# A change to a kernel

A Trainium2 kernel in raw Bass. Each change is traced through the code before it is run; then its result is given, and at the end why.

## The inputs

From the reference program:

~~~python
D_MODEL = 2048
BATCH = 1
SEQ = 256
DEPTH = 1
M_HEADS = 4
M_HEAD_DIM = 256
M_WIDTH = M_HEADS * M_HEAD_DIM
M_CHUNK = 64
M_CONV = 4
A_HEADS = 8
A_HEAD_DIM = 128
A_WIDTH = A_HEADS * A_HEAD_DIM
MOBA_BLOCK = 256
MOBA_TOPK = 3
Q_CHUNK = 16
REL_BUCKETS = 32
REL_MAX_DIST = 128
N_GROUPS = 4
EXP_PER_GROUP = 8
N_EXPERTS = N_GROUPS * EXP_PER_GROUP
TOP_K_IN_GROUP = 2
D_FF_EXPERT = 256
N_BRANCH = 2
RMS_EPS = 1e-6
LN_EPS = 1e-5
IN_COLS = 4 * M_WIDTH + 2 * M_HEADS + 3 * A_WIDTH + N_BRANCH * D_MODEL
kernel_name = 'hybrid_mlstm_moba_hmoe'
_drawn_inputs = setup_inputs
def setup_inputs(seed: int = 0) -> dict:
    key = jax.random.key(seed)
    ks = jax.random.split(key, 20)
    f32 = jnp.float32
    def nrm(k, shape, scale):
        return jax.random.normal(k, shape, f32) * scale
    i_bias = nrm(ks[4], (DEPTH, M_HEADS), 0.1)
    f_bias = jnp.linspace(3.0, 6.0, M_HEADS, dtype=f32)[None, :] + nrm(ks[5], (DEPTH, M_HEADS), 0.1)
    return {
        'x': nrm(ks[0], (BATCH, SEQ, D_MODEL), 1.0),
        'norm1_g': 1.0 + nrm(ks[1], (DEPTH, D_MODEL), 0.02),
        'w_in': nrm(ks[2], (DEPTH, D_MODEL, IN_COLS), D_MODEL ** -0.5),
        'conv_w': nrm(ks[3], (DEPTH, M_CONV, 2 * M_WIDTH), M_CONV ** -0.5),
        'if_bias': jnp.concatenate([i_bias, f_bias], axis=-1),
        'mnorm_g': 1.0 + nrm(ks[6], (DEPTH, M_WIDTH), 0.02),
        'w_branch_m': nrm(ks[7], (DEPTH, M_WIDTH, D_MODEL), M_WIDTH ** -0.5),
        'w_branch_a': nrm(ks[8], (DEPTH, A_WIDTH, D_MODEL), A_WIDTH ** -0.5),
        'w_out': nrm(ks[9], (DEPTH, D_MODEL, D_MODEL), D_MODEL ** -0.5),
        'rel_bias': nrm(ks[10], (REL_BUCKETS, A_HEADS), 0.5),
        'norm2_g': 1.0 + nrm(ks[11], (DEPTH, D_MODEL), 0.02),
        'w_grp': nrm(ks[12], (DEPTH, D_MODEL, N_GROUPS), D_MODEL ** -0.5),
        'b_grp': nrm(ks[13], (DEPTH, N_GROUPS), 0.01),
        'w_exp': nrm(ks[14], (DEPTH, D_MODEL, N_EXPERTS), D_MODEL ** -0.5),
        'b_exp': nrm(ks[15], (DEPTH, N_EXPERTS), 0.01),
        'w1': nrm(ks[16], (DEPTH, N_EXPERTS, D_MODEL, D_FF_EXPERT), D_MODEL ** -0.5),
        'w3': nrm(ks[17], (DEPTH, N_EXPERTS, D_MODEL, D_FF_EXPERT), D_MODEL ** -0.5),
        'w2': nrm(ks[18], (DEPTH, N_EXPERTS, D_FF_EXPERT, D_MODEL), D_FF_EXPERT ** -0.5),
        'final_g': 1.0 + nrm(ks[19], (D_MODEL,), 0.02),
    }
def setup_inputs(seed=0):
    import zlib
    import numpy as np
    out = dict(_drawn_inputs(seed))
    spreads = {}
    factors = {'mnorm_g': 3.285, 'b_grp': 4.928, 'b_exp': 11.581, 'final_g': 8.509, 'norm2_g': 2.76}
    for name, (base, spread) in spreads.items():
        noise = np.random.default_rng([zlib.crc32(name.encode()), seed]).standard_normal(out[name].shape)
        drawn = base * np.exp(spread * noise) if base else spread * noise
        out[name] = __import__('jax').numpy.asarray(drawn.astype(out[name].dtype))
    for name, factor in factors.items():
        out[name] = (out[name] * factor).astype(out[name].dtype)
    return out
~~~

## The kernel

This version passes the check below. Parts that the changes do not touch are left out, as marked.

~~~python
from contextlib import ExitStack, contextmanager
import numpy as np
import concourse.bass as bass
from concourse import mybir
F32 = mybir.dt.float32
F32R = mybir.dt.float32r
I32 = mybir.dt.int32
ALU = mybir.AluOpType
ACT = mybir.ActivationFunctionType
AX = mybir.AxisListType
ds = bass.ds
P = 128
T = 256
TT = T // P
D = 2048
DC = D // P
# ... lines 17 to 22 left out
GROUPS, PER_GROUP = 4, 8
EXPERTS = GROUPS * PER_GROUP
FF = 256
FC = FF // P
# ... lines 27 to 32 left out
COL_GATES = COL_VA + A_WIDTH
UNIT = 256
HALF_K = DC // 2
RAW = 4
# ... lines 37 to 43 stand in the diff
UNITS_VO = 2 * M_WIDTH // UNIT
UNITS_VA = A_WIDTH // UNIT
UNITS_GATES = 2 * D // UNIT
UNITS_BRANCH = D // UNIT
# ... lines 48 to 56 left out
SLOTS = 64
PAIRS = 2 * T
CHUNKS = T // SLOTS
GROUPS_OUT = TT * D // 512
N_PAIRS = EXPERTS // 2
PARTS = 4
PART_K = DC // 2
REV = 384
G1_ROW, CONV_ROW, MN_ROW = 0, DC, DC + CONV * DC
G2_ROW = MN_ROW + M_WIDTH // P
PARAM_ROWS = G2_ROW + DC
# ... lines 68 to 78 left out
class Steps:
    def __init__(self, eng, sem):
        self.eng, self.sem, self.n, self.loops = eng, sem, 0, []
    def done(self, ins):
        ins.then_inc(self.sem, 1)
        self.n += 1
        value = self.n
        for i, per in self.loops:
            value = i * per + value
        self.eng.wait_ge(self.sem, value)
    @contextmanager
    def loop(self, start, end, per):
        entered = self.n
        with self.eng.Fori(start, end) as i:
# ... lines 93 to 97 left out
        self.n = entered + (end - start) * per
def layer(nc, x, norm1_g, w_in, conv_w, if_bias, mnorm_g, w_branch_m, w_branch_a, w_out, rel_bias,
          norm2_g, w_grp, b_grp, w_exp, b_exp, w1, w3, w2, final_g, onehot, out):
    ctx = ExitStack()
    with ctx:
        place = {"at": 2048, "end": 229 * 1000}
        def sb(name, shape, dt=F32, at=None):
            size = int(np.prod(shape[1:])) * 4
            where = place["at"] if at is None else at
            if at is None:
                place["at"] += (size + 31) // 32 * 32
            assert where + size <= place["end"], (name, where + size)
            return nc.alloc_sbuf_tensor_at(name, shape, dt, offset=where)
        def sem(name):
            return ctx.enter_context(nc.semaphore(name))
        KB = 1024
        AT_TOK = place["at"]
        AT_ACT = AT_TOK + 24 * KB
        AT_WRAW = AT_ACT + 32 * KB
        AT_WSPLIT = AT_WRAW + 32 * KB
        AT_GATES = AT_WSPLIT + 32 * KB
# ... lines 119 to 122 left out
        act_split = sb("act_split", [P, DC, 2, T], F32R, at=AT_ACT)
        wraw = sb("wraw", [P, RAW, HALF_K, UNIT], at=AT_WRAW)
        wsplit = sb("wsplit", [P, 2, HALF_K, 2, UNIT], F32R, at=AT_WSPLIT)
        gates = sb("gates", [P, 2 * DC, T], at=AT_GATES)
        xin = sb("xin", [P, TT, D], at=AT_GATES)
        qk = sb("qk", [P, 32, T], at=AT_QK)
        br_split = sb("br_split", [P, DC, 2, T], F32R, at=AT_QK)
        x2 = sb("x2", [P, TT, D], at=AT_TOK)
        xg = sb("xg", [P, DC, PAIRS + SLOTS], at=AT_TOK + 16 * KB)
        w13 = [sb("w13_a", [P, 2, DC, FF], at=AT_GATES), sb("w13_b", [P, 2, DC, FF], at=AT_WRAW)]
        AT_W2 = (place["end"] - 16 * KB) // 32 * 32
# ... lines 134 to 143 left out
        before = sb("before", [P, P])
# ... lines 145 to 193 left out
        iota_s = sb("iota_s", [P, PAIRS], at=AT_PHASE)
        fold_r = sb("fold_r", [P, GROUPS + EXPERTS], at=AT_CONV + 6400)
        lgT = sb("lgT", [P, T], at=AT_CONV + 6656)
        place["at"] = AT_PHASE + 2 * KB + 256
        brt = sb("brt", [P, GROUPS + EXPERTS])
        sq2 = sb("sq2", [P, TT, UNITS_OUT])
        lr = sb("lr", [P, TT, GROUPS + EXPERTS])
        iota_e = sb("iota_e", [P, EXPERTS])
        AT_HID = place["at"]
        place["at"] += 2 * KB
        iota_c = sb("iota_c", [P, CHUNKS, SLOTS])
        assert place["at"] - 3 * KB - 256 < AT_CONV, "what is written while w_out streams"
        rt = sb("rt", [P, 5, TT, EXPERTS])
        sc = sb("sc", [P, 12, TT])
        table = sb("table", [P, 2, EXPERTS])
        oh = sb("oh", [P, TT, 2, EXPERTS])
        mk = sb("mk", [P, TT, EXPERTS], F32R)
        wt = sb("wt", [P, TT, EXPERTS])
        rank = sb("rank", [P, TT, EXPERTS])
# ... lines 213 to 215 left out
        pos = sb("pos", [P, TT, EXPERTS])
        starts = sb("starts", [P, EXPERTS, CHUNKS])
        starts_i = sb("starts_i", [1, EXPERTS, CHUNKS], I32)
        most_i = sb("most_i", [1, 1], I32)
        AT_SEL = place["at"]
        sel = sb("sel", [P, TT, PAIRS], F32R)
        rms_diag = sb("rms_diag", [P, TT, P])
        assert place["at"] <= AT_W2
        xe = [sb("xe_a", [P, DC, SLOTS], at=AT_QK), sb("xe_b", [P, DC, SLOTS], at=AT_QK + 4 * KB)]
        xe_first = sb("xe_first", [P, DC, SLOTS], at=AT_TOK + 52 * KB)
# ... lines 226 to 240 left out
        ps = ctx.enter_context(nc.psum_tensor("ps", [P, 8, 512], F32))
        rev_dram = nc.dram_tensor("rev_dram", (A_HEADS, REV), F32, kind="Internal").ap()
        x_loaded = [sem("x_loaded_0"), sem("x_loaded_1")]
        par_loaded, late_loaded = sem("par_loaded"), sem("late_params_loaded")
        ident_ready, consts = sem("ident_ready"), sem("consts_ready")
        raw_loaded = [sem(f"raw_loaded{i}") for i in range(RAW)]
        rounded, split, used, acc_free = sem("rounded"), sem("split"), sem("used"), sem("acc_free")
        dve_s, pool_s = sem("dve_step"), sem("pool_step")
        squares, normed, turned, hi_ready, bank_free = (sem(n) for n in (
            "squares", "normed", "turned", "hi_ready", "bank_free"))
        param_turned, param_ready, wif_hi, wif_ready = (sem(n) for n in (
            "param_turned", "param_ready", "wif_hi", "wif_ready"))
        rev_summed, rev_ready, rev_stored, flip_loaded = (sem(n) for n in (
            "rev_summed", "rev_ready", "rev_stored", "bias_loaded"))
        conv_ready, conv_sig, first_tap, silu_done = (sem(n) for n in (
            "conv_ready", "conv_sigmoid", "first_tap", "silu_done"))
        if_products, if_copied, if_summed, absf_ready, expf_ready, onef_ready, lnf_ready, ls_ready, cum_summed, aa_ready = (
 sem(n) for n in ("if_products", "if_copied", "if_summed", "absf_ready", "expf_ready", "onef_ready", "lnf_ready",
                             "ls_ready", "cum_summed", "aa_ready"))
        aa_turned, aaT_ready, aa_spread, negM_ready, negM_turned, negMT_ready, mt_ready, expm_ready = (
            sem(n) for n in ("aa_turned", "aaT_ready", "aa_spread", "negM_ready", "negM_turned",
                             "negMT_ready", "mt_ready", "expm_ready"))
        o_ready, staged = sem("o_sigmoid_ready"), sem("staged")
        logits, scores, decay_arg, decay_exp = (sem(n) for n in (
            "logits_summed", "scores_summed", "decay_arg", "decay_exp"))
        negmax, prob_exp, prob_ready, scored_ready = (sem(n) for n in (
            "negmax_ready", "prob_exp", "prob_ready", "scored_ready"))
        prob_turned, num_summed, probT_ready, hm_ready, ha_summed, hm_turned, br_hi, br_lo = (
            sem(n) for n in ("prob_turned", "num_summed", "probT_ready", "hm_ready", "ha_summed",
                             "hm_turned", "branch_hi", "branch_lo"))
        root_go, root_done, gate_sig, y_sum, y_hi, y_ready = (sem(n) for n in (
            "root_go", "root_done", "gate_sigmoid", "y_sum", "y_hi", "y_ready"))
        x2_loaded, x2_ready, moe_par, iotas = (sem(n) for n in (
            "x2_loaded", "x2_ready", "expert_params_loaded", "iotas_ready"))
        squares2, x2_turned, x2T_ready, routed, wrt_ready = (sem(n) for n in (
            "squares2", "x2_turned", "x2T_ready", "router_summed", "router_weights_ready"))
        x2hi_ready, x2lo_ready = sem("x2hi_ready"), sem("x2lo_ready")
        lg_summed, lg_ready = sem("logits_by_expert_summed"), sem("logits_by_expert_copied")
        gexp_go, gexp_done, mk_ready, rank_summed, sel_ready, xg_summed, xg_act, xg_dve, tab_ready = (
            sem(n) for n in ("group_exp_go", "group_exp_done", "chosen_ready", "rank_summed",
                             "selection_ready", "gathered", "gathered_even", "gathered_odd",
                             "table_ready"))
        w13_loaded = [[sem(f"{w}_loaded_{h}") for h in ("first", "second")] for w in ("w1", "w3")]
        w2_loaded = [sem(f"w2_loaded{slot}") for slot in range(2)]
        w2_last = [sem(f"w2_last_piece{n}_loaded") for n in range(4)]
        xe_ready, h_parts, sg_ready, hid_ready, hid_turned, hidT_ready, y_summed, ys_ready = (
            sem(n) for n in ("xe_ready", "hidden_parts", "hidden_sigmoid", "hid_ready", "hid_turned",
                             "hidT_ready", "ye_summed", "ye_ready"))
        rms_diag_ready, rms_summed, rank_read, x2_whole, x2_final, sel_first, w3_last = (sem(n) for n in (
            "rms_diag_ready", "rms_row_summed", "ranks_and_rms_row_read", "x2_whole", "x2_final", "first_choice_marked",
# ... lines 291 to 296 stand in the diff
        out_right = [sem("out_right_0"), sem("out_right_1")]
        dve_x = sem("dve_expert_step")
        win_v = w_in.rearrange("(h k p) n -> p h k n", h=2, p=P)
        wout_v = w_out.rearrange("(h k p) n -> p h k n", h=2, p=P)
# ... lines 301 to 304 left out
        w1_v = w1.rearrange("e (p c) f -> p e c f", c=DC)
        w3_v = w3.rearrange("e (p c) f -> p e c f", c=DC)
# ... lines 307 to 309 left out
        def halves_sum(bank):
            return bank.rearrange("p (a n) -> p n a", a=2)
        tail_groups = [(0, 0), (1, 0), (0, 1), (1, 1), (0, 2), (1, 2), (0, 3), (1, 3)]
        tail_banks = (6, 7, 0, 1)
# ... lines 314 to 320 stand in the diff
            with eng.If(most < SLOTS + 1):
                experts(1)
            with eng.Else():
                experts(CHUNKS)
            eng.end_ifs()
        @contextmanager
        def passes(eng, chunks, steps=None, per=0):
            if chunks == 1:
                yield 0
            elif steps is None:
                with eng.Fori(0, chunks) as c:
                    yield c
            else:
                with steps.loop(0, chunks, per) as c:
# ... lines 335 to 337 left out
        def _(sp):
            for t in range(TT):
                sp.dma_start(xin[:, t], x_v[:, t]).then_inc(x_loaded[t], 16)
            def load(slot, src, half):
                if half is not None:
                    sp.wait_ge(split, half + (1 - RAW))
                sp.dma_start(wraw[:, slot], src).then_inc(raw_loaded[slot], 16)
            def pair(col, half):
                for q in range(PAIR_HALVES):
                    load(q, win_v[:, q % 2, :, ds(col + (q // 2) * UNIT, UNIT)],
                         None if half is None else half + q)
            def pairs(start, units, col, unit):
                with sp.Fori(start, units // 2) as i:
                    pair(i * (2 * UNIT) + col, i * PAIR_HALVES + 2 * unit)
            pair(COL_QK, None)
            sp.dma_start(wif_raw[:], w_in[:, COL_IF:COL_QA].rearrange("(k p) n -> p k n", p=P)).then_inc(late_loaded, 16)
            sp.dma_start(ifb[:], if_bias.partition_broadcast(P)).then_inc(late_loaded, 16)
            sp.dma_start(relb[:], rel_bias).then_inc(late_loaded, 16)
            sp.dma_start(onehot_s[:], onehot).then_inc(late_loaded, 16)
            sp.dma_start(g2T[:], norm2_g.rearrange("(p c) -> p c", c=DC)).then_inc(late_loaded, 16)
            pairs(1, UNITS_QK, COL_QK, 0)
            sp.wait_ge(rev_ready, 1)
            sp.dma_start(rev_dram, rev[:]).then_inc(rev_stored, 16)
            sp.wait_ge(rev_stored, 16)
            for h in range(A_HEADS):
                sp.dma_start(bias_at[:, h], bass.AP(tensor=rev_dram.tensor, offset=h * REV + 1,
# ... lines 364 to 368 left out
            with sp.Fori(0, UNITS_BRANCH // 2) as i:
# ... lines 370 to 372 left out
            sp.wait_ge(br_lo, M_HEADS + 1)
            sp.dma_start(x2[:], x_v).then_inc(x2_loaded, 16)
            for q in range(PAIR_HALVES):
                load(q, wout_v[:, q // 2, :, (q % 2) * UNIT:(q % 2 + 1) * UNIT], 2 * UNIT_OUT + q)
            with sp.Fori(1, UNITS_OUT // 2) as i:
# ... lines 378 to 380 left out
            def load_part(b, e, part):
                w, h = divmod(part, 2)
                load_steps(b, e, w, h * PART_K, (h + 1) * PART_K, w13_loaded[w][h])
            def load_steps(b, e, w, first, end, loaded):
                sp.dma_start(w13[b][:, w, first:end], (w1_v, w3_v)[w][:, e, first:end]).then_inc(loaded, 16)
            def load_rows(slot, b, e):
                sp.dma_start(w2s[slot][b][:], w2_v[:, e]).then_inc(w2_loaded[slot], 16)
            sp.wait_ge(y_ready, UNITS_BRANCH + 1)
            for part in range(PARTS):
                load_part(0, 0, part)
            load_rows(0, 0, 0)
            for part in range(PARTS):
                sp.wait_ge(split, HALVES - 3 + part)
                load_part(1, 1, part)
            sp.wait_ge(used, HALVES - 1)
            load_rows(0, 1, 1)
            sp.wait_ge(used, HALVES)
            load_rows(1, 1, 3)
            sp.wait_ge(routed, 1)
            sp.wait_ge(x2lo_ready, UNITS_OUT)
            load_rows(1, 0, 2)
            def experts(chunks):
                def parts_done(i, part):
                    sp.wait_ge(h_parts, (i - 1) * (PARTS * chunks) + (PARTS * (chunks - 1) + part + 2))
                def next_hidden(i):
                    for w, w_v in enumerate((w1_v, w3_v)):
                        parts_done(i, 2 * w + 1)
                        for b in range(2):
                            sp.dma_start(w13[b][:, w], w_v[:, ds(i * 2 + b, 1)]).then_inc(w13_loaded[w][0], 16)
                def rows_free(i):
                    sp.wait_ge(y_summed, (i - 2) * (4 * chunks) + (4 * chunks + 1))
                def next_rows(i, slot):
# ... lines 413 to 422 stand in the diff
                    next_rows(i + 1, (i + 1) % 2)
                next_hidden(HALF_LEAD - 1)
                for i in range(HALF_LEAD, NO_LEAD):
                    rows_free(i)
# ... lines 427 to 429 left out
                with sp.Fori(NO_LEAD // 2, N_PAIRS // 2 - 1) as j:
# ... lines 431 to 433 left out
                for part in range(PARTS):
                    parts_done(LAST - 1, part)
                    for b in range(2):
                        load_part(b, 2 * (LAST - 1) + b, part)
                next_rows(LAST - 1, 0)
                for part in range(PARTS - 1):
                    parts_done(LAST, part)
                    for b in range(2):
                        load_part(b, 2 * LAST + b, part)
                parts_done(LAST, PARTS - 1)
                for first, loaded in ((DC // 2, w13_loaded[1][1]), (DC * 3 // 4, w3_last)):
                    for b in range(2):
                        load_steps(b, 2 * LAST + b, 1, first, first + DC // 4, loaded)
                rows_free(LAST)
                for n in range(4):
                    cols = slice(n * 512, (n + 1) * 512)
                    for b in range(2):
                        sp.dma_start(w2s[1][b][:, :, cols], w2_v[:, 2 * LAST + b, :, cols]).then_inc(w2_last[n], 16)
                load_final_g(chunks)
            def load_final_g(chunks):
                sp.wait_ge(xe_ready, EXPERTS * chunks)
                sp.dma_start(fin_g[:], final_g.partition_broadcast(P)).then_inc(fing_loaded, 16)
            by_most(sp, experts)
            for h in range(2):
                for t in (1, 0):
                    cols = slice(h * (D // 2), (h + 1) * (D // 2))
                    sp.wait_ge((out_left, out_right)[h][t], h + 1)
                    sp.dma_start(out_v[:, t, cols], fin[:, t, cols]).then_inc(out_stored, 16)
            sp.wait_ge(out_stored, 16 * 2 * TT)
        @block.gpsimd
        def _(pool):
            steps = Steps(pool, pool_s)
            for primed in (silu_done, hm_turned, ha_summed, br_lo, y_sum, y_ready, x2_ready, h_parts,
# ... lines 467 to 505 left out
            pool.iota(iota_e[:], pattern=[[1, EXPERTS]], base=-SLOTS, channel_multiplier=0,
                      allow_small_or_imprecise_dtypes=True)
            pool.iota(iota_s[:], pattern=[[1, PAIRS]], base=0, channel_multiplier=0,
                      allow_small_or_imprecise_dtypes=True).then_inc(iotas, 1)
            root(22, TT, M_HEADS + 3)
# ... lines 511 to 516 stand in the diff
                cols = slice(n * 512, (n + 1) * 512)
                pool.tensor_tensor(x2g[:, t, cols], x2[:, t, cols], fin_g[:, cols], ALU.mult).then_inc(x2g_ready, 1)
            root(42, TT, M_HEADS + 4)
        @block.scalar
        def _(act):
# ... lines 522 to 529 left out
            def round_half(q, turn, half):
                act.wait_ge(raw_loaded[q % RAW], turn)
                if half is not None:
# ... lines 533 to 538 left out
            for g in range(DC // 2):
                if g % (DC // 4) == 0:
                    round_half(g // (DC // 4), 16, None)
# ... lines 542 to 636 left out
            act.dma_start(wrt[:, :, GROUPS:GROUPS + EXPERTS], w_exp.rearrange("(c p) n -> p c n", p=P)).then_inc(moe_par, 16)
# ... lines 638 to 642 left out
            def out_unit(i, u, end=False):
                n = i * 2 + u
                cols = ds(i * (2 * UNIT) + u * UNIT, UNIT)
                if not (end and u == 1):
# ... lines 647 to 649 left out
                if not end:
                    round_one(UNIT_OUT, 2 * u + 4, i)
                act.wait_ge(x2_ready, n + 2)
                if end and u == 1:
                    x2T_copy(u, n)
                act.activation(x2hi[:, :, cols], x2u[:, u], ACT.Copy).then_inc(x2hi_ready, 1)
                if end and u == 1:
# ... lines 657 to 667 left out
            out_unit(UNITS_OUT // 2 - 1, 0, end=True)
            out_unit(UNITS_OUT // 2 - 1, 1, end=True)
            act.wait_ge(gexp_go, 1)
            for t in range(TT):
                last = act.activation(rt[:, 4, t, 0:GROUPS], lr[:, t, 0:GROUPS], ACT.Exp, bias=sc[:, 1, t:t + 1],
                                      accum_out=sc[:, 2, t:t + 1])
            last.then_inc(gexp_done, 1)
            act.wait_ge(gexp_go, 2)
            act.activation(sc[:, 6], sc[:, 5], ACT.Exp).then_inc(gexp_done, 1)
            for c in range(0, DC, 2):
                act.wait_ge(xg_summed, c + 1)
                act.activation(xg[:, c, 0:PAIRS], ps[:, gather_bank(c)], ACT.Copy, scale=g2T[:, c:c + 1]).then_inc(xg_act, 1)
            def silu_and_turn(s):
                act.wait_ge(h_parts, s * PARTS + 3)
                act.wait_ge(slots_ready, s + 2)
                act.wait_ge(hid_ready, s + 1)
                act.activation(sg[:], ps[:, 0, 0:FF], ACT.Sigmoid, scale=slot_rms[:, 0:1]).then_inc(sg_ready, 1)
                act.wait_ge(hid_turned, s + 2)
                act.wait_ge(y_summed, s * 4 + 1)
# ... lines 687 to 698 stand in the diff
                        silu_and_turn(s)
                        ys_round(s, 0, 2)
                        ys_round(s, 2, 4)
                if chunks == 1:
# ... lines 703 to 710 left out
            def final_squares(n):
                for g in (2 * n, 2 * n + 1):
                    t, cols = tail_groups[g][0], slice(n * 512, (n + 1) * 512)
# ... lines 714 to 723 left out
            scaled(0, slice(0, D // 2)).then_inc(out_left[0], 1)
            for t in (1, 0):
                scaled(t, slice(D // 2, D * 3 // 4)).then_inc(out_right[t], 1)
        @block.tensor
        def _(pe):
# ... lines 729 to 736 left out
            for g in range(DC // 2):
                if g == DC // 2 - 1:
# ... lines 739 to 745 left out
            def channel_half(banks, q, first, last_half, chunk_ready=None):
                w = wsplit[:, q % 2]
                for b in range(2):
                    for k in range(HALF_K):
# ... lines 750 to 752 left out
                        pe.matmul(banks[b], w[:, k, 0, b * P:(b + 1) * P], a, start=first and k == 0,
# ... lines 754 to 759 left out
            def token_half_in_place(banks, q, first, last_half):
                w = wsplit[:, q % 2]
                for t in range(TT):
                    for k in range(HALF_K):
                        a = act_of(q, k)
                        hi, lo = (a[:, part, t * P:(t + 1) * P] for part in range(2))
                        pe.matmul(banks[t][:, 0:UNIT], hi, w[:, k, 0], start=first and k == 0, stop=False)
# ... lines 767 to 770 left out
            def token_half(banks, q, first, last_half, rows_half=None):
                rows_half = q % 2 if rows_half is None else rows_half
                w = wsplit[:, q % 2]
                for t in range(TT):
                    for k in range(HALF_K):
                        a = act_of(rows_half, k)
                        pe.matmul(banks[t], a[:, 0, t * P:(t + 1) * P], w[:, k], start=first and k == 0,
# ... lines 778 to 781 left out
            def half(kind, q, half_no, unit_no, bank=0):
                pe.wait_ge(split, half_no + 1)
                if q % 2 == 0 and unit_no is not None:
# ... lines 785 to 883 left out
            def branch_pair(i):
                for q in range(PAIR_HALVES):
# ... lines 886 to 889 left out
                    for b in range(2):
                        bank = ps[:, 4 * (1 - q // 2) + 2 * (q % 2) + b]
                        for k in range(HALF_K):
                            a = br_split[:, (q % 2) * HALF_K + k]
                            hi, lo = (w[:, k, part, b * P:(b + 1) * P] for part in range(2))
# ... lines 895 to 904 left out
            n_r = GROUPS + EXPERTS
# ... lines 906 to 919 left out
            def out_pair(i, end=False):
                for u in range(2):
                    kind = token_half_in_place if end and u == 1 else token_half
# ... lines 923 to 939 left out
            out_pair(UNITS_OUT // 2 - 1, end=True)
# ... lines 941 to 950 left out
            pe.matmul(ps[:, 1, 0:EXPERTS], before_r[:], mk[:, 0], start=True, stop=True)
            pe.matmul(ps[:, 1, EXPERTS:2 * EXPERTS], ones_r[:], mk[:, 0], start=True, stop=False)
            pe.matmul(ps[:, 1, EXPERTS:2 * EXPERTS], before_r[:], mk[:, 1], start=False, stop=True)
            for t in range(TT):
                last = pe.matmul(ps[:, 1, 2 * EXPERTS:3 * EXPERTS], ones_r[:], mk[:, t], start=t == 0, stop=t == TT - 1)
# ... lines 956 to 964 left out
            parts = [part[:].rearrange("p t (q c) -> p t c q", c=DC) for part in (x2hi, x2lo)]
            def gather(c, t):
                for k, part in enumerate(parts):
                    last = pe.matmul(ps[:, gather_bank(c)], part[:, t, c], sel[:, t], start=t == 0 and k == 0,
                                     stop=t == TT - 1 and k == 1)
                if t == TT - 1:
# ... lines 971 to 984 stand in the diff
                pe.wait_ge(hidT_ready, s + 1)
                for t in range(TT):
# ... lines 987 to 1002 stand in the diff
                        if isinstance(i, int) and i == LAST and w == 1 and k == DC * 3 // 4:
                            pe.wait_ge(w3_last, 32)
                        for b in range(2):
                            last = pe.matmul(ps[b * SLOTS:(b + 1) * SLOTS, 2 * w, 0:FF], operands[b][:, k], w13[b][:, w, k],
                                             start=k == 0, stop=k == DC - 1)
                    last.then_inc(h_parts, 1)
                    if part == 0:
# ... lines 1010 to 1015 stand in the diff
                pe.wait_ge(slots_ready, s + 2)
                for f in range(FC):
                    last = pe.transpose(ps[:, 1, f * P:(f + 1) * P], hid[:, f * P:(f + 1) * P], ident[:])
                last.then_inc(hid_turned, 1)
            def rows(load_no, s, slot, ns=range(4)):
                pe.wait_ge(hidT_ready, s + 2)
                pe.wait_ge(ys_ready, s * 2 + 1)
                if load_no is not None:
                    pe.wait_ge(w2_loaded[slot], load_no * 32 + 32)
                for n in ns:
                    if load_no is None:
                        pe.wait_ge(w2_last[n], 32)
                    for f in range(FC):
                        for b in range(2):
                            last = pe.matmul(ps[b * SLOTS:(b + 1) * SLOTS, 2 + n],
                                             hidT[:, f, b * SLOTS:(b + 1) * SLOTS],
# ... lines 1032 to 1039 left out
            def scatter(s, half, groups):
                for g in groups:
                    if g % 4 == 0:
                        pe.wait_ge(ys_ready, s * 2 + (g // 4 + 2))
# ... lines 1044 to 1049 stand in the diff
                            s = i * chunks + c
                            hidden(i, s, xe)
# ... lines 1052 to 1058 stand in the diff
                    pair_in_chunks(LAST - 2, N_PAIRS // 2 - 2, 1)
# ... lines 1060 to 1068 stand in the diff
                with pe.Fori(0, N_PAIRS // 2 - 2) as j:
                    hidden_and_scatter(j * 2 + 1, 0)
                    rows(j, j * 2 + 1, 1)
                    hidden_and_scatter(j * 2 + 2, 1)
# ... lines 1073 to 1095 left out
        def _(dve):
# ... lines 1097 to 1133 left out
            for c in range(DC):
# ... lines 1135 to 1144 left out
            def conv_pair(i, steps):
                for u in range(2):
# ... lines 1147 to 1158 left out
                    for j in range(1, CONV):
                        for b in range(2):
                            tap = params[:, ds(i * 4 + (CONV_ROW + j * DC + 2 * u + b), 1)]
# ... lines 1162 to 1426 left out
            GMAX, GNEG, GSUM, EMAX, E2MAX, E_DIFF, E_EXP, FIRST, W_1, W_2 = range(10)
            def by_token(row, n):
                return sc[:, row].unsqueeze(2).to_broadcast([P, TT, n])
            def first_of(chosen, values, top, n):
                iota_n = iota_e[:, 0:n].unsqueeze(1).to_broadcast([P, TT, n])
                for t in range(TT):
                    last = dve.scalar_tensor_tensor(rt[:, 1, t, 0:n], values[:, t], sc[:, top, t:t + 1], iota_e[:, 0:n],
                                                    ALU.is_ge, ALU.mult)
                steps.done(last)
                steps.done(dve.tensor_reduce(sc[:, FIRST], rt[:, 1, :, 0:n], AX.X, ALU.min))
                steps.done(dve.tensor_tensor(chosen, iota_n, by_token(FIRST, n), ALU.is_equal))
# ... lines 1438 to 1446 left out
            steps.done(dve.tensor_reduce(sc[:, GMAX], g_log, AX.X, ALU.max))
            first_of(rt[:, 2, :, 0:GROUPS], g_log, GMAX, GROUPS)
            steps.done(dve.tensor_scalar(rt[:, 2, :, 0:GROUPS], rt[:, 2, :, 0:GROUPS], -MASKED, MASKED, ALU.mult, ALU.add))
            for t in range(TT):
                last = dve.tensor_tensor(rt[:, 0, t].rearrange("p (g e) -> p g e", g=GROUPS),
                                         e_log[:, t].rearrange("p (g e) -> p g e", g=GROUPS),
                                         rt[:, 2, t, 0:GROUPS].unsqueeze(2).to_broadcast([P, GROUPS, PER_GROUP]), ALU.add)
            steps.done(last)
            steps.done(dve.tensor_reduce(sc[:, EMAX], rt[:, 0], AX.X, ALU.max))
            dve.tensor_scalar(sc[:, GNEG], sc[:, GMAX], -1.0, None, ALU.mult).then_inc(gexp_go, 1)
            first_of(oh[:, :, 0], rt[:, 0], EMAX, EXPERTS)
            steps.done(dve.scalar_tensor_tensor(rt[:, 0], oh[:, :, 0], 2 * MASKED, rt[:, 0], ALU.mult, ALU.add))
            steps.done(dve.tensor_reduce(sc[:, E2MAX], rt[:, 0], AX.X, ALU.max))
            dve.tensor_tensor(sc[:, E_DIFF], sc[:, E2MAX], sc[:, EMAX], ALU.subtract).then_inc(gexp_go, 1)
            first_of(oh[:, :, 1], rt[:, 0], E2MAX, EXPERTS)
            dve.tensor_tensor(mk[:], oh[:, :, 0], oh[:, :, 1], ALU.add).then_inc(mk_ready, 1)
# ... lines 1463 to 1468 left out
            ranks = ps[:, 1, 0:2 * EXPERTS].rearrange("p (t e) -> p t e", t=TT)
            steps.done(dve.tensor_tensor_scan(table[:, 1, 1:], ones[:, 0:EXPERTS - 1], ps[:, 1, 2 * EXPERTS:3 * EXPERTS - 1],
                                              0.0, ALU.mult, ALU.add))
            steps.done(dve.tensor_tensor(pos[:], ranks, table[:, 1:2].to_broadcast([P, TT, EXPERTS]), ALU.add))
            for k in range(2):
                last = dve.tensor_tensor(rt[:, k], oh[:, :, k], pos[:], ALU.mult)
            steps.done(last)
            steps.done(dve.tensor_reduce(stat[:, 44:48], rt[:, 0:2].rearrange("p k t e -> p (k t) e"), AX.X, ALU.add))
            for t in range(TT):
                dve.tensor_scalar(sel[:, t], iota_s[:], stat[:, 44 + t:45 + t], None, ALU.is_equal).then_inc(sel_first, 1)
                if t == 1:
                    dve.tensor_copy(rank[:], ranks)
                    dve.tensor_copy(table[:, 0], ps[:, 1, 2 * EXPERTS:3 * EXPERTS])
                    dve.wait_ge(rms_summed, 1)
                    dve.tensor_copy(rms_row[:], ps[:, 0, 0:T]).then_inc(rank_read, 1)
# ... lines 1484 to 1505 stand in the diff
                for c in range(first, end, 2):
                    dve.wait_ge(xg_summed, c + 1)
                    dve.tensor_scalar(xg[:, c, 0:PAIRS], ps[:, gather_bank(c)], g2T[:, c:c + 1], None, ALU.mult).then_inc(xg_dve, 1)
                dve.wait_ge(xg_act, end // 2)
                dve.wait_ge(xg_dve, end // 2)
            def make_x2():
                for t in range(TT):
                    dve.tensor_tensor(x2[:, t], x2hi[:, t].bitcast(F32), x2lo[:, t].bitcast(F32), ALU.add).then_inc(x2_whole, 1)
                dve.wait_ge(x2_whole, TT)
            def copy_tokens(starts_at, s):
                dve.wait_ge(h_parts, s * PARTS + 1)
                for b, at in enumerate(starts_at):
                    dve.tensor_copy(xe[b][:], xg[:, :, ds(at, SLOTS)]).then_inc(xe_ready, 1)
            def make_mix(i, c, s):
                dve.wait_ge(mix_turned, s + 1)
                dve.wait_ge(iotas, 2)
                for b in range(2):
                    for t in range(TT):
                        last = dve.tensor_scalar(mix[:, t, b * SLOTS:(b + 1) * SLOTS],
                                                 iota_c[:, ds(c, 1)].rearrange("p c s -> p (c s)"),
                                                 rank[:, t, ds(i * 2 + b, 1)], wt[:, t, ds(i * 2 + b, 1)],
                                                 ALU.is_equal, ALU.mult)
                last.then_inc(mix_ready, 1)
            def slots(s, half, free_at=None):
                dve.wait_ge(mix_turned, s + 2)
                if free_at is not None:
# ... lines 1532 to 1535 left out
                steps_x.done(dve.scalar_tensor_tensor(sg[:], turned_mix, 0.0, rms_row[:], ALU.is_gt, ALU.mult,
                                                      accum_out=slot_rms[:, 0:1]))
                dve.tensor_tensor(slot_both[:], slot_rms[:], slot_w[:], ALU.mult).then_inc(slots_ready, 1)
            def gate(s):
                dve.wait_ge(sg_ready, s + 1)
                dve.wait_ge(slots_ready, s + 2)
                steps_x.done(dve.scalar_tensor_tensor(sg[:], ps[:, 0, 0:FF], slot_rms[:, 0:1], sg[:], ALU.mult, ALU.mult))
            def up(s):
                dve.wait_ge(h_parts, s * PARTS + (PARTS + 1))
                dve.wait_ge(hid_turned, s + 1)
                dve.scalar_tensor_tensor(hid[:].rearrange("p (j q) -> p q j", j=FC),
                                         ps[:, 2, 0:FF].rearrange("p (q j) -> p q j", j=FC), slot_both[:, 0:1],
                                         sg[:].rearrange("p (q j) -> p q j", j=FC), ALU.mult, ALU.mult).then_inc(hid_ready, 1)
            def ys_split_part(rounded_at, n, end):
                dve.wait_ge(ys_rounded, rounded_at)
                dve.tensor_tensor(ys_lo[n // 2][:, n % 2 * 512:(n % 2 + end - n) * 512],
                                  ps[:, 2 + n:2 + end].rearrange("p a n -> p (a n)"),
                                  ys_hi[:, n * 512:end * 512].bitcast(F32), ALU.subtract).then_inc(ys_ready, 1)
# ... lines 1554 to 1563 left out
            def tail_add(groups):
                for g in groups:
                    dve.wait_ge(scattered, LAST * GROUPS_OUT + (g + 2))
                    dve.wait_ge(added, LAST * GROUPS_OUT + 1)
                    t, n = tail_groups[g]
                    cols = x2[:, t, n * 512:(n + 1) * 512]
# ... lines 1570 to 1576 stand in the diff
                        with steps_x.loop(0, chunks, 2) as c:
                            s = i * chunks + c
                            copy_tokens(starts_of(i, c), s)
                            make_mix(i, c, s)
                            slots(s, 0, s * GROUPS_OUT + 1)
                            gate(s)
                            up(s)
                            ys_split(s)
                            add(s, range(GROUPS_OUT))
                    dve.wait_ge(added, N_PAIRS * chunks * GROUPS_OUT + 1)
# ... lines 1587 to 1600 stand in the diff
                def pair(i, half):
                    ys_split(i - 1)
                    slots(i, half, (i - 1) * GROUPS_OUT + 1)
                    add(i - 1, (0, 1, 2, 3))
# ... lines 1605 to 1608 left out
                with steps_x.loop(0, N_PAIRS // 2 - 1, 4) as j:
                    for n in (1, 2):
# ... lines 1611 to 1613 left out
                        make_mix(i + 1, 0, i + 1)
# ... lines 1615 to 1629 left out
            for t in (1, 0):
                cols = slice(D * 3 // 4, D)
# ... lines 1632 to 1652 left out
~~~

## The check

Each version is built for the chip and then run in the instruction-level simulator with its race detector on. The run must end, and the outputs must be finite and agree with the reference within bounds. A version can fail by a data race, a semaphore race, a deadlock, NaN or inf, wrong values, a read of memory that it has not written, or a refusal by the build. The simulator fills memory that was never written with NaN and refuses most reads of bytes that still belong to an earlier tile.

## Change 1, to the kernel above

~~~diff
--- before.py
+++ after.py
@@ -37,7 +37,7 @@
 PAIR_HALVES = 4
 WARM = 24
 WARM_ROUTE, WARM_SELECT = 18, 6
-EARLY = 12
+AHEAD, QUARTER = 5, 4
 HALF_LEAD, NO_LEAD = 5, 8
 UNITS_QK = 2 * M_WIDTH // UNIT
 UNITS_QKA = 2 * A_WIDTH // UNIT
@@ -291,6 +291,9 @@
             "w3_last_quarter_loaded"))
         mix_ready, mix_turned, slots_ready, scattered, added, ys_rounded = (sem(n) for n in (
             "mix_ready", "mix_turned", "slots_ready", "scattered", "added", "ye_rounded"))
+        first_used, xe_first_ready, pad_zeroed = (sem(n) for n in (
+            "first_pair_quarters_used", "first_pair_second_rows_ready", "gathered_rows_pad_zeroed"))
+        w13_first = [sem("w1_pair_1_even_quarters_loaded"), sem("w3_pair_1_even_quarters_loaded")]
         fing_loaded, squares3, squares_total, out_stored, x2g_ready = (sem(n) for n in (
             "final_g_loaded", "squares3", "squares_total", "out_stored", "x2g_ready"))
         out_left = [sem("out_left_0"), sem("out_left_1")]
@@ -314,7 +317,7 @@
         LAST_COLUMNS = 6
         LAST = N_PAIRS - 1
         def gather_bank(c):
-            return (c + 2) % 8 if c < 14 else c - 12
+            return 3 + c % AHEAD
         def by_most(eng, experts):
             eng.wait_ge(tab_ready, 1)
             most = eng.value_load(most_i[0:1, 0:1], min_val=0, max_val=T)
@@ -413,10 +416,26 @@
                     rows_free(i)
                     for b in range(2):
                         load_rows(slot, b, ds(i * 2 + b, 1))
-                for part in range(PARTS):
-                    parts_done(1, part)
+                def pair_1_quarter(w, q):
                     for b in range(2):
-                        load_part(b, 2 + b, part)
+                        load_steps(b, 2 + b, w, q * QUARTER, (q + 1) * QUARTER, w13_loaded[w][q // 2] if q % 2 else w13_first[w])
+                if chunks > 1:
+                    for part in range(PARTS):
+                        w, h = divmod(part, 2)
+                        parts_done(1, part)
+                        for q in (2 * h, 2 * h + 1):
+                            pair_1_quarter(w, q)
+                else:
+                    for n, (w, q) in enumerate(((0, 0), (0, 1), (0, 2), (1, 0))):
+                        sp.wait_ge(first_used, n + 1)
+                        pair_1_quarter(w, q)
+                    parts_done(1, 1)
+                    pair_1_quarter(0, 3)
+                    for n, q in ((5, 1), (6, 2)):
+                        sp.wait_ge(first_used, n)
+                        pair_1_quarter(1, q)
+                    parts_done(1, 3)
+                    pair_1_quarter(1, 3)
                 next_rows(2, 0)
                 for i in range(2, HALF_LEAD - 1):
                     next_hidden(i)
@@ -511,6 +530,7 @@
             pool.wait_ge(routed, 1)
             pool.iota(iota_c[:], pattern=[[SLOTS, CHUNKS], [1, SLOTS]], base=0,
                       channel_multiplier=0, allow_small_or_imprecise_dtypes=True).then_inc(iotas, 1)
+            pool.memset(xg[:, :, PAIRS:], 0.0).then_inc(pad_zeroed, 1)
             pool.wait_ge(fing_loaded, 16)
             for g, (t, n) in enumerate(tail_groups[:LAST_COLUMNS]):
                 pool.wait_ge(x2_final, g + 1)
@@ -687,12 +707,12 @@
                 act.activation(hidT[:].rearrange("p f n -> p (f n)"), ps[:, 1, 0:FC * P], ACT.Copy).then_inc(hidT_ready, 1)
                 act.wait_ge(scattered, s * GROUPS_OUT + 1)
             def ys_round(s, n, end):
+                act.wait_ge(x2_whole, TT)
                 act.wait_ge(y_summed, s * 4 + (end + 1))
                 act.activation(ys_hi[:, n * 512:end * 512], ps[:, 2 + n:2 + end].rearrange("p a n -> p (a n)"),
                                ACT.Copy).then_inc(ys_rounded, 1)
             def experts(chunks):
                 act.activation(spare[:], ident[:, 0:1], ACT.Sigmoid)
-                act.wait_ge(x2_whole, TT)
                 with act.Fori(0, N_PAIRS if chunks > 1 else LAST) as i:
                     with passes(act, chunks) as c:
                         s = i * chunks + c
@@ -971,14 +991,13 @@
                     last.then_inc(xg_summed, 1)
             for t in range(TT):
                 pe.wait_ge(sel_ready, t + 1)
-                for c in range(8):
-                    if t == 0 and c == 6:
-                        pe.wait_ge(rank_read, 1)
+                for c in range(AHEAD):
                     gather(c, t)
-            for c in range(8, DC):
-                pe.wait_ge((xg_act, xg_dve)[c % 2], (c - (8 if c < 14 else 6)) // 2 + 1)
-                for t in range(TT):
-                    gather(c, t)
+            def gather_chunks(first, end):
+                for c in range(first, end):
+                    pe.wait_ge((xg_act, xg_dve)[(c - AHEAD) % 2], (c - AHEAD) // 2 + 1)
+                    for t in range(TT):
+                        gather(c, t)
             def turn_mix(s):
                 pe.wait_ge(mix_ready, s + 1)
                 pe.wait_ge(slots_ready, s + 1)
@@ -987,16 +1006,10 @@
                     last = pe.transpose(ps[:, 1, (FC + t) * P:(FC + t + 1) * P], mix[:, t], ident[:])
                 last.then_inc(mix_turned, 1)
             def hidden(i, s, operands, between=((), (), (), ())):
-                first = operands[1] is xe_first
-                if not first:
-                    pe.wait_ge(xe_ready, s * 2 + 2)
+                pe.wait_ge(xe_ready, s * 2 + 2)
                 pe.wait_ge(hid_ready, s + 1)
                 for part in range(PARTS):
                     w, h = divmod(part, 2)
-                    if first and part < 2:
-                        pe.wait_ge(xg_act, (EARLY, DC)[part] // 2)
-                        pe.wait_ge(xg_dve, (EARLY, DC)[part] // 2)
-                        pe.wait_ge(xe_ready, part + 1)
                     second_halves = {0: 32, LAST - 1: 96, LAST: 128}.get(i, 64) if isinstance(i, int) else 64
                     pe.wait_ge(w13_loaded[w][h], second_halves if h else i * 32 + 32)
                     for k in range(h * PART_K, (h + 1) * PART_K):
@@ -1010,6 +1023,33 @@
                         turn_mix(s)
                     for more in between[part]:
                         more()
+            def first_quarter(w, q):
+                if w == 0:
+                    pe.wait_ge(xg_act, (q + 1) * QUARTER // 2)
+                    pe.wait_ge(xg_dve, (q + 1) * QUARTER // 2)
+                    if q < 3:
+                        pe.wait_ge(xe_first_ready, q + 1)
+                    else:
+                        pe.wait_ge(xe_ready, 2)
+                pe.wait_ge(w13_loaded[w][q // 2], 32)
+                for k in range(q * QUARTER, (q + 1) * QUARTER):
+                    for b, rows_of in enumerate((xg[:, :, 0:SLOTS], xe_first)):
+                        last = pe.matmul(ps[b * SLOTS:(b + 1) * SLOTS, 2 * w, 0:FF], rows_of[:, k], w13[b][:, w, k],
+                                         start=k == 0, stop=k == DC - 1)
+                if q < 3:
+                    last.then_inc(first_used, 1)
+                else:
+                    last.then_inc(h_parts, 2)
+            def first_hidden():
+                for q, end in ((0, 6), (1, 10), (2, 14)):
+                    gather_chunks(end - QUARTER if q else AHEAD, end)
+                    first_quarter(0, q)
+                turn_mix(0)
+                gather_chunks(14, DC)
+                first_quarter(1, 0)
+                first_quarter(0, 3)
+                for q in range(1, 4):
+                    first_quarter(1, q)
             def turn(s):
                 pe.wait_ge(hid_ready, s + 2)
                 pe.wait_ge(hidT_ready, s + 1)
@@ -1044,6 +1084,7 @@
                     pe.wait_ge(added, s * GROUPS_OUT + max(1, g))
                     scatter_group(6 + g % 2, half, *group_place(g)).then_inc(scattered, 1)
             def experts(chunks):
+                pe.wait_ge(rank_read, 1)
                 if chunks > 1:
                     def pair_in_chunks(i, load_no, slot):
                         with pe.Fori(0, chunks) as c:
@@ -1052,7 +1093,10 @@
                             turn(s)
                             rows(load_no, s, slot)
                             scatter(s, 0, range(GROUPS_OUT))
+                    gather_chunks(AHEAD, DC)
                     pair_in_chunks(0, 0, 0)
+                    for w in range(2):
+                        pe.wait_ge(w13_first[w], 64)
                     with pe.Fori(0, N_PAIRS // 2 - 2) as j:
                         pair_in_chunks(j * 2 + 1, j, 1)
                         pair_in_chunks(j * 2 + 2, j + 1, 0)
@@ -1060,9 +1104,11 @@
                     pair_in_chunks(LAST - 1, N_PAIRS // 2 - 1, 0)
                     pair_in_chunks(LAST, None, 1)
                     return
-                hidden(0, 0, (xg[:, :, 0:SLOTS], xe_first))
+                first_hidden()
                 turn(0)
                 rows(0, 0, 0)
+                for w in range(2):
+                    pe.wait_ge(w13_first[w], 64)
                 def hidden_and_scatter(i, half, order=((0, 1), (2, 3), (4, 5), (6, 7))):
                     hidden(i, i, xe, [[lambda groups=groups: scatter(i - 1, half, groups)] for groups in order])
                     turn(i)
@@ -1484,22 +1530,23 @@
                 dve.wait_ge(sel_first, t + 1)
                 dve.scalar_tensor_tensor(sel[:, t], iota_s[:], stat[:, 46 + t:47 + t], sel[:, t].bitcast(F32),
                                          ALU.is_equal, ALU.add).then_inc(sel_ready, 1)
-            dve.wait_ge(gexp_done, 2)
-            steps.done(dve.tensor_scalar(sc[:, W_1], sc[:, E_EXP], 1.0, None, ALU.add))
-            steps.done(dve.tensor_tensor(sc[:, W_1], sc[:, W_1], sc[:, GSUM], ALU.mult))
-            steps.done(dve.reciprocal(sc[:, W_1], sc[:, W_1]))
-            steps.done(dve.tensor_tensor(sc[:, W_2], sc[:, W_1], sc[:, E_EXP], ALU.mult))
-            steps.done(dve.tensor_tensor(wt[:], oh[:, :, 0], by_token(W_1, EXPERTS), ALU.mult))
-            steps.done(dve.tensor_tensor(rt[:, 3], oh[:, :, 1], by_token(W_2, EXPERTS), ALU.mult))
-            dve.tensor_tensor(wt[:], wt[:], rt[:, 3], ALU.add)
+            dve.wait_ge(rank_read, 1)
             dve.tensor_reduce(stat[:, 35:36], table[:, 0], AX.X, ALU.max)
             for c in range(CHUNKS):
                 last = dve.tensor_scalar(starts[:, :, c], table[:, 1], float(c * SLOTS), float(PAIRS), ALU.add, ALU.min)
             steps.done(last)
             dve.tensor_copy(starts_i[:], starts[0:1])
             dve.tensor_copy(most_i[:], stat[0:1, 35:36]).then_inc(tab_ready, 1)
-            dve.memset(xg[:, :, PAIRS:], 0.0)
             steps_x = Steps(dve, dve_x)
+            def weights():
+                dve.wait_ge(gexp_done, 2)
+                steps_x.done(dve.tensor_scalar(sc[:, W_1], sc[:, E_EXP], 1.0, None, ALU.add))
+                steps_x.done(dve.tensor_tensor(sc[:, W_1], sc[:, W_1], sc[:, GSUM], ALU.mult))
+                steps_x.done(dve.reciprocal(sc[:, W_1], sc[:, W_1]))
+                steps_x.done(dve.tensor_tensor(sc[:, W_2], sc[:, W_1], sc[:, E_EXP], ALU.mult))
+                steps_x.done(dve.tensor_tensor(wt[:], oh[:, :, 0], by_token(W_1, EXPERTS), ALU.mult))
+                steps_x.done(dve.tensor_tensor(rt[:, 3], oh[:, :, 1], by_token(W_2, EXPERTS), ALU.mult))
+                steps_x.done(dve.tensor_tensor(wt[:], wt[:], rt[:, 3], ALU.add))
             def starts_of(i, c, experts=(0, 1)):
                 return [dve.value_load(starts_i[0:1, ds(i * 2 + b, 1), ds(c, 1)], min_val=0, max_val=PAIRS) for b in experts]
             def gathered(first, end):
@@ -1570,7 +1617,9 @@
                     dve.tensor_tensor(cols, cols, ps[:, tail_banks[g % 4]], ALU.add).then_inc(x2_final, 1)
             def experts(chunks):
                 steps_x.n = 0
+                dve.wait_ge(pad_zeroed, 1)
                 if chunks > 1:
+                    weights()
                     gathered(1, DC)
                     make_x2()
                     with steps_x.loop(0, N_PAIRS, 2 * chunks) as i:
@@ -1587,14 +1636,21 @@
                     dve.memset(spare[:], 0.0).then_inc(x2_final, GROUPS_OUT)
                     return
                 second, = starts_of(0, 0, (1,))
-                gathered(1, EARLY)
-                dve.tensor_copy(xe_first[:, 0:EARLY], xg[:, 0:EARLY, ds(second, SLOTS)]).then_inc(xe_ready, 1)
-                gathered(EARLY + 1, DC)
-                dve.tensor_copy(xe_first[:, EARLY:], xg[:, EARLY:, ds(second, SLOTS)]).then_inc(xe_ready, 1)
-                make_mix(0, 0, 0)
-                make_x2()
+                for q in range(4):
+                    gathered(q * QUARTER + 1, (q + 1) * QUARTER)
+                    ks = slice(q * QUARTER, (q + 1) * QUARTER)
+                    copy = dve.tensor_copy(xe_first[:, ks], xg[:, ks, ds(second, SLOTS)])
+                    if q < 3:
+                        copy.then_inc(xe_first_ready, 1)
+                    else:
+                        copy.then_inc(xe_ready, 2)
+                    if q == 0:
+                        weights()
+                    if q == 1:
+                        make_mix(0, 0, 0)
                 slots(0, 0)
                 gate(0)
+                make_x2()
                 up(0)
                 copy_tokens(starts_of(1, 0), 1)
                 make_mix(1, 0, 1)
~~~

### Trace

1. Hunks in order.
- Constants: `EARLY` goes, `AHEAD, QUARTER = 5, 4` come.
- Semaphores: `first_used`, `xe_first_ready`, `pad_zeroed` and two `w13_first`.
- `gather_bank` becomes `3 + c % AHEAD`, banks 3 to 7.
- SP: pair 1 of w1/w3 is loaded by quarters, on two semaphores per matrix.
- Pool: zeroes `xg[:, :, PAIRS:]` after `iota_c`.
- ACT: the wait on `x2_whole` moves into `ys_round`.
- PE: five chunks are gathered before the branch and the rest inside it; `hidden` loses its first case; `first_quarter` and `first_hidden` are added; `experts` waits on `rank_read`.
- PE: both paths wait for `w13_first` after pair 0.
- DVE: the weight arithmetic moves into `weights()` on `steps_x`; the pad memset goes; `xe_first` is copied by quarters; `make_mix(0, 0, 0)` moves earlier and `make_x2()` later.

2. Gather banks. Chunks 0..4 take banks 3..7, all within the old first six banks 2..7, which needed no `rank_read`. Chunk 5 takes bank 3 and waits `(xg_act, xg_dve)[0] >= 1`, chunk 0's evacuation by ACT. Chunk 6 waits `xg_dve >= 1`, chunk 1. Chunk 9 waits `xg_act >= 3`, the third even chunk, 4, also in bank 7. Chunk 15 waits `xg_act >= 6`, chunk 10, bank 3. Each count names the right tenant of the bank.

3. Do the ranks in bank 1 and the rms row in bank 0 survive? Hidden writes banks 0 and 2, and `turn_mix` writes bank 1. All follow `pe.wait_ge(rank_read, 1)`, incremented by the DVE copy of bank 0, which comes after its copies of bank 1. DVE itself now waits on `rank_read` before `table` is reduced; that replaces the ordering lost with the removed `steps.done` calls.

4. Can PE, DVE and ACT block each other at the branch? PE stops at `tab_ready` after five gathers. DVE reaches `tab_ready` without needing a gather. ACT's even-chunk loop precedes its branch and only needs PE to continue. This part does not cycle.

5. `first_hidden` by hand.
- q=0: PE gathers 5, then needs `xg_act >= 2`, `xg_dve >= 2`, `xe_first_ready >= 1`. DVE `gathered(1, 4)` takes 1 and 3, then copies.
- q=1: PE gathers 6..9 and needs counts 4 and 4. DVE takes 5 and 7; chunk 7's sum is available.
- q=2: PE gathers 10..13 and needs 6 and 6. DVE takes 9 and 11.
- `turn_mix(0)` needs `mix_ready >= 1`, supplied after DVE's q=1 copy. Its inputs are `weights()` (`gexp_done` 2, issued by ACT before its gather loop) and `iotas` 2.
- PE gathers 14 and 15, runs (1,0), then (0,3), which needs counts 8 and 8 and `xe_ready >= 2`. DVE takes 13 and 15, both summed, then increments by 2.
No wait needs a later instruction of its own chain.

6. `h_parts`: primed at 1, it becomes 3 after (0,3) and 5 after (1,3). ACT `s * PARTS + 3` is 3 at s=0, w1 complete. `up(0)` and `copy_tokens(.., 1)` wait for 5. SP `parts_done(1, 1)` is 3 and `parts_done(1, 3)` is 5. No wait for 2 or 4 remains on the short path. An increment above 1 already appears on a DVE memset in the printed passing code, `then_inc(x2_final, GROUPS_OUT)`.

7. Do pair 1's loads overwrite weights still in use? `first_used` reaches 1,2,3,4,5,6 after (0,0),(0,1),(0,2),(1,0),(1,1),(1,2). SP overwrites exactly these after the same counts. The TensorE page gives in-order matmul completion, so each count covers earlier reads. Quarters 3 wait for 3 and 5 of `h_parts`.

8. Could a pair 1 increment meet PE's wait for 32? `w13_loaded[0][0]` rises with quarter (0,1), after `first_used >= 2`; both 32-waits have passed by then. `w13_loaded[1][0]` rises after 5, again past both. The `[w][1]` semaphores rise after `h_parts` 3 or 5. Even quarters put 2 × 32 = 64 on `w13_first[w]`, and PE waits for the full 64. Each `w13_loaded` still gains 32, so later values 64, 96 and 128 hold. The DMA page's warning about partial counts is met by full totals.

9. ACT and DVE order for pair 0. `slots(0, 0)` needs `mix_turned` 2, given by `turn_mix(0)`. `gate(0)` needs `sg_ready` 1, and ACT gives it after `h_parts` 3 and `slots_ready` 2. Had ACT still waited on `x2_whole`, this would cycle, since `make_x2` now follows `gate`; the wait sits in `ys_round` instead. Then `make_x2`, `up`, PE `turn`, ACT `hidT` and `ys_round` run in a chain.

10. What is written before `make_x2` that was not? `sg` and the slot buffers, while DVE has yet to read `x2hi` and `x2lo`. And `make_mix(0, 0, 0)` now writes `mix` while PE still reads `sel` and `x2hi` for chunks 10..15. The addresses of `mix`, `sg` and the mix copies are in lines 226 to 240 or others left out; no printed line shows an overlap. `hid`, `hidT` and `ys_hi` are written only after `make_x2` by the chain of step 9.

11. The pad memset. `xg` spans `AT_TOK` + 16 KB to + 52 KB (16 × 576 × 4 = 36864 bytes), partly over `act_split`. Could w_out matmuls still read there? Pool waits `routed`, and router sums follow the output projection on in-order PE if the name holds; the incrementing line is left out. A DVE read for `x2lo` in that range cannot be judged, since the address of `x2u` is left out. The operand is SBUF, fp32 and legal on Pool. DVE waits `pad_zeroed` before any dynamic slice; PE's direct slice stops at 64.

12. Reuse after pair 0: `rows` writes banks 2..5. PE passed `xg_act` 8 and `xg_dve` 8 in (0,3), so gather readers are gone; bank 2 is read by `up`, before `hidT_ready`. Hidden halves b=0,1 occupy separate quadrants, so each `start` clears only its own bits; gathers and transposes use other banks.

13. Long path: `gather_chunks(AHEAD, DC)` precedes pair 0. DVE runs `weights()`, seven steps, after `n = 0`, so loop entries shift by 7, and `done` adds `i * per` to `n`. SP's `parts_done(1, part)` covers the last chunk. Here too `w13_first` totals 64.

14. Weighing: all printed counts, banks and waits agree. The riskiest new access is SP's early overwrite of pair 1 quarters, closed by `sp.wait_ge(first_used, n + 1)`. Second come the earlier `mix` and `sg` writes and the Pool memset, whose aliasing is not visible. A pass is forecast; should it fail, a data race over aliased SBUF is the likeliest form.

Verdict before the run: it passes the check (chance of passing: 75 in 100).

### Result

The version passed the check. It also gave the right result on a Trainium2 chip.

## Why change 1 passed

A near version failed with a data race:

~~~text
RaceCondition: Single-core race (core 0)
READ(table_129) without proper synchronization with prior op WRITE(table_129) which is DVE instruction #614, but this READ is only synchronized with DVE instructions through #612.
Prior Instruction I-7629 : DVE TensorCopy out=[dt.float32@table_129_set:[[64, 128], [1, 32]]] in=[dt.float32@ps_set+576:[[4096, 128], [1, 32]]] 
Current Instruction I-7634 : DVE TensorReduce out=[dt.float32@stat_78_set+35:[[64, 128], [1, 1]]] in=[dt.float32@table_129_set:[[64, 128], [1, 32]]] op=AluOpType.max axis=AxisListType.X 
~~~

From that version to this one:

~~~diff
--- before.py
+++ after.py
@@ -1531,4 +1531,5 @@
                 dve.scalar_tensor_tensor(sel[:, t], iota_s[:], stat[:, 46 + t:47 + t], sel[:, t].bitcast(F32),
                                          ALU.is_equal, ALU.add).then_inc(sel_ready, 1)
+            dve.wait_ge(rank_read, 1)
             dve.tensor_reduce(stat[:, 35:36], table[:, 0], AX.X, ALU.max)
             for c in range(CHUNKS):
~~~

The weak place is the DVE code just before `tab_ready`. The old code ran the weight arithmetic between the `table` copy and its reader, and six of its operations ended in `steps.done`. Those waits also covered the earlier copy `dve.tensor_copy(table[:, 0], ps[:, 1, 2 * EXPERTS:3 * EXPERTS])`. The change moves that arithmetic into `weights()`, so `dve.tensor_reduce(stat[:, 35:36], table[:, 0], AX.X, ALU.max)` loses them.

What remains of the waits on DVE's own increments is `dve.wait_ge(sel_first, t + 1)`, whose increment is issued before the `rank` and `table` copies. The near version's message fits: the write is DVE #614 and the read is synchronized only through #612. The sole line added since is `dve.wait_ge(rank_read, 1)`. `rank_read` is raised by the `rms_row` copy, issued after the `table` copy on the same engine, so its completion covers #614.

The message gives the rule: a DVE read needs a wait or an explicit drain that covers the earlier DVE write. The Trainium skill's VectorE page also says that the DRAIN does not make a same-engine read-after-write safe, but that one intervening DVE op removed the measured hazard. Such ops stand here, so the chip may not show the near version's fault; not run on a chip. This version passed the check and gave the right result on one.

The trace in hindsight. The forecast was right. Step 3 decided it: it saw that `rank_read` "replaces the ordering lost with the removed `steps.done` calls", the exact fault of the near version. One detail is false: step 1 puts the pair 1 loads "on two semaphores per matrix", but the printed `pair_1_quarter` uses three, `w13_first[w]` for the even quarters and `w13_loaded[w][0]` and `w13_loaded[w][1]` for quarters 1 and 3. Step 8 treats them correctly, so the forecast does not rest on the slip. Recounted: six `steps.done` removed; chunk 15 waits for 6 on `xg_act` and reuses chunk 10's bank 3; each `w13_first` gains 4 × 16 = 64; `h_parts` goes 1, 3, 5; `weights()` has seven steps. Steps 10 and 11 rested on left-out addresses for `mix`, `sg` and `x2u`, and step 11 on the unseen `routed` increment; step 9 assumed the priming of `mix_turned`. The clean run with the race detector settles those doubts for the path that it took. Step 13's long path is covered only if the test's routing reached it, which the result does not show.

To carry over. When a block of DVE arithmetic is moved away, list every earlier DVE write that its `steps.done` waits also covered, and check that each later reader still has before it a wait or an explicit drain that covers that write, such as a wait on the increment of that write or of a later DVE compute instruction.
